# A change to a kernel

A Trainium2 kernel in raw Bass. Each change is traced through the code before it is run; then its result is given, and at the end why.

## The inputs

From the reference program:

~~~python
D_MODEL = 1024
BATCH = 1
SEQ = 256
DEPTH = 2
HEAD_DIM = 64
N_HEADS = D_MODEL // HEAD_DIM
D_MIX = N_HEADS * HEAD_DIM
H_A = N_HEADS // 2
H_B = N_HEADS - H_A
H_C = N_HEADS // 2
H_D = N_HEADS - H_C
D_FF = 256 * ((8 * D_MODEL + 3 * 256 - 1) // (3 * 256))
FFN_RES_WEIGHT = 0.5
Q_BLOCK = 128
MOBA_BLOCK = 256
MOBA_TOPK = 3
MOBA_Q_BLOCK = 64
DILATED_BRANCHES = ((128, 1), (512, 4), (2048, 16))
ROPE_THETA = 10000.0
RMS_EPS = 1e-6
N_EVEN = (DEPTH + 1) // 2
N_ODD = DEPTH // 2
DEPTH_2 = 1
NORM_EPS = 1e-6
PLE_DIM = 256
RW_HEADS = 8
RW_HEAD_DIM = 64
RW_WIDTH = RW_HEADS * RW_HEAD_DIM
RW_DECAY_LORA = 64
RW_ICLR_LORA = 64
RW_GATE_LORA = 128
RW_GN_EPS = 64e-5
RW_COLS = 3 * RW_WIDTH + 2 * RW_DECAY_LORA + 2 * RW_ICLR_LORA + RW_GATE_LORA
MLA_HEADS = 8
MLA_NOPE_DIM = 64
MLA_ROPE_DIM = 32
MLA_V_DIM = 64
MLA_QK_DIM = MLA_NOPE_DIM + MLA_ROPE_DIM
MLA_Q_RANK = 256
MLA_KV_RANK = 128
MLA_COLS = MLA_Q_RANK + MLA_KV_RANK + MLA_ROPE_DIM
N_BRANCHES = 2
def setup_inputs(seed=0):
    out = dict(first_inputs(seed))
    for name, value in second_inputs(seed + 1).items():
        if name != "x":
            out[name + "_2"] = value
    return out
def setup_inputs(seed=0):
    import zlib
    import numpy as np
    out = dict(_drawn_inputs(seed))
    spreads = {}
    factors = {'norm_ffn1': 2.891,
     'g_q_b': 7.936,
     'g_k_b': 8.0,
     'b_f': 3.716,
     'g_q_c': 6.557,
     'g_k_c': 6.888,
     'g_q_d': 8.0,
     'g_k_d': 8.0,
     'norm_ffn2': 3.442,
     'rw_w2_2': 64.0,
     'rw_a0_2': 3.967,
     'rw_k_k_2': 28.072,
     'rw_k_a_2': 8.646,
     'rw_gn_w_2': 26.584,
     'rw_gn_b_2': 64.0,
     'mla_g_qa_2': 8.0,
     'mla_g_kva_2': 5.497,
     'g_ple_2': 63.96,
     'rw_r_k_2': 5.367,
     'g_ffn_2': 8.0,
     'peer_u_2': 2.873}
    for name, (base, spread) in spreads.items():
        noise = np.random.default_rng([zlib.crc32(name.encode()), seed]).standard_normal(out[name].shape)
        drawn = base * np.exp(spread * noise) if base else spread * noise
        out[name] = __import__('jax').numpy.asarray(drawn.astype(out[name].dtype))
    for name, factor in factors.items():
        out[name] = (out[name] * factor).astype(out[name].dtype)
    return out
~~~

## The kernel

This version passes the check below. Parts that the changes do not touch are left out, as marked.

~~~python
from contextlib import ExitStack
import concourse.bass as bass
import numpy as np
from concourse import mybir
F32 = mybir.dt.float32
U32 = mybir.dt.uint32
F32R = mybir.dt.float32r
I32 = mybir.dt.int32
ACT = mybir.ActivationFunctionType
ALU = mybir.AluOpType
AX = mybir.AxisListType
P = 128
T = 256
D = 1024
KC = D // P
# ... lines 16 to 97 left out
    for name, at in VEC.items():
# ... lines 99 to 106 left out
def build(nc, A, out):
    ctx = ExitStack()
    with ctx:
        sb = lambda name, shape, dt=F32: ctx.enter_context(nc.sbuf_tensor(name + "_sb", shape, dt))
# ... lines 111 to 113 left out
        xn = sb("xn", [P, KC, T])
        sq_at = nc.sbuf_base
        sq = sb("sq", [P, KC, T])
        RING = 6
# ... lines 118 to 128 left out
        bank = [ctx.enter_context(nc.psum_tensor(f"bank{b}", [P, 512], F32)) for b in range(8)]
# ... lines 130 to 144 left out
        slot_loaded = [sem(f"slot{i}_loaded") for i in range(RING)]
# ... lines 146 to 150 left out
        full = [sem(f"bank{b}_full") for b in range(8)]
        free = [sem(f"bank{b}_free") for b in range(8)]
        dve_done, act_done, pool_done = sem("dve_done"), sem("act_done"), sem("pool_done")
        named = {}
        def S(name):
            if name not in named:
                named[name] = sem(name)
            return named[name]
# ... lines 159 to 167 left out
        whi = lambda f, kind, g: parts[:, PAIR[kind, half_of(f, g)] :][:, 0:2048]
        wlo = lambda f, kind, g: parts[:, PAIR[kind, half_of(f, g)] + 2048 :][:, 0:2048]
# ... lines 170 to 192 left out
        def place(kind, g):
            if (kind, g) in (("down", 0), ("up", 1)):
                return 3 if kind == "down" else 4
            if kind == "down":
                return 3 * g + 4 if g < GROUPS - 1 else FFN_SLOTS - 1
            return (max(3 * g - 1, 0)) + (kind == "up")
        fill_of, fills = {}, [0] * 8
        def plan(label, b):
            fills[b] += 1
            assert label not in fill_of, label
            fill_of[label] = (b, fills[b])
        def fill_begin(pe, label):
            b, n = fill_of[label]
            if n > 1:
                pe.wait_ge(free[b], n - 1)
            return bank[b]
        def fill_end(ins, label):
            ins.then_inc(full[fill_of[label][0]], 1)
        def take(eng, label):
            b, n = fill_of[label]
            eng.wait_ge(full[b], n)
            return bank[b]
        def give(ins, label):
            ins.then_inc(free[fill_of[label][0]], 1)
        def filled(eng, label):
            b, n = fill_of[label]
            eng.wait_ge(full[b], n)
        def emptied(eng, label):
            b, n = fill_of[label]
# ... lines 222 to 229 left out
        at = {}
# ... lines 231 to 249 left out
        at["pg"] = k; k += 4
# ... lines 251 to 258 left out
        slot = lambda k, *shape: ring[:, k % RING, 0 : int(np.prod(shape))].rearrange("p (k n) -> p k n", k=shape[0])
# ... lines 260 to 309 left out
        def plan_layer(l):
            plan(("rcol", l), 3)
            for s in range(QKV_SLOTS):
                for j, label in enumerate(chunks_of(l, s)):
                    plan(label, 4 + (2 * s + j) % 3)
# ... lines 315 to 431 left out
        DOTS = view(10896, 2, P)
        WT = view(11152, 2, P)
        PEX = view(11408, 2, P)
        ND = 8
        DG = [view(11664 + P * j, P) for j in range(ND)]
        JUNK = [sq[:, 4 * j : 4 * j + 4, :].rearrange("p a b -> p (a b)") for j in range(2)]
        spare = con[:, CON["heads"] : CON["heads"] + 3 * D]
        assert CON["heads"] + 3 * D <= CON["inv"]
        ROW = [view(12688 + 2 * D * j, 2 * D) for j in range(6)] + [spare[:, 0 : 2 * D]]
        HTOK = [spare[:, 2 * D : 3 * D], view(D, D)]
        NR = len(ROW)
        UNITS = [(tb, h) for tb in range(2) for h in range(8)]
        SQSUM = SCR[:, 0, :]
        XG = view(0, KC, P)
        EARLY_HEADS = 3
        BOTH = 2
        ASKED = [(0, 0), (1, 0), (2, 0), (0, 1), (1, 1), (2, 1)] + [(h, BOTH) for h in range(EARLY_HEADS, 8)]
        ask_of = lambda h, tb: (h, tb if h < EARLY_HEADS else BOTH)
        blocks_of = lambda part: (0, 1) if part == BOTH else (part,)
        span_of = lambda part: slice(0, T) if part == BOTH else slice(part * P, (part + 1) * P)
        qp_of = lambda h, part, c: 2 * (ASKED.index((h, part)) % 2) + c
        LATE = {}
        for r, h in ((4, 0), (7, 1), (10, 2)):
            LATE[r], LATE[r + 1], LATE[r + 2] = ("query", h, 1, 0), ("query", h, 1, 1), ("scores", h, 1, 0)
        LATE[13] = ("tokens", 1, 0, 0)
# ... lines 457 to 462 stand in the diff
        SQT = view(6144, 8, P)
# ... lines 464 to 470 stand in the diff
        plan_norm(2)
        plan_norm(3)
        plan_norm(4)
        plan_layer(1)
        plan_norm(5)
        plan_norm(6)
        plan(("u", 18), 6)
        def plan_in2(i):
            for half in range(2):
                plan(("u", 2 * IN2_ORDER[i] + half), 7 - half)
        for i in range(3):
            plan_in2(i)
        plan(("mssq", 0), 4)
        plan(("mssq", 1), 5)
        plan_in2(3)
        for h in range(8):
            plan(("mq", h), h % 4)
        for h in range(8):
            plan(("mk", h), h % 4)
        plan_in2(4)
        for i in range(5, 8):
            plan_in2(i)
        for pair in range(2):
            for d in range(2):
# ... lines 495 to 551 left out
        for tb in range(2):
# ... lines 553 to 565 left out
        for tb in range(2):
# ... lines 567 to 569 left out
            for i in range(2):
                plan(("pg", tb, i), 5 + i)
            plan(("tsum", 9, tb), 7)
        def residual_done(eng, n, pairs=range(4)):
            for m in pairs:
                if n in (1, 3, 4, 6):
                    eng.wait_ge(x_ready, 4 * {1: 0, 3: 1, 4: 2, 6: 3}[n] + m + 1)
                elif n:
# ... lines 578 to 580 left out
        def _(sp):
# ... lines 582 to 586 left out
            def ffn(f):
                gate, up, down = ffn_w[f]
                def part(kind, g, i=0):
                    k = at["ffn", f] + place(kind, g)
                    n0 = i * 512 + g * 256
                    if kind == "down":
                        fetch(k, slot(k, 2, D), down[bass.ds(n0, 256), :].rearrange("(k p) n -> p k n", p=P), i)
                    else:
                        fetch(k, slot(k, KC, 256), rows(gate if kind == "gate" else up)[:, :, bass.ds(n0, 256)], i)
# ... lines 596 to 609 left out
            def square(k0, w, n):
                for s in range(n):
                    fetch(k0 + s, slot(k0 + s, KC, 256), rows(w)[:, :, s * 256 : (s + 1) * 256])
            sp.wait_ge(loaded_x, 16)
            for l, w_in in ((0, A["w_in_ab"][0]), (1, A["w_in_cd"][0])):
                ffn(2 * l)
                for s in range(QKV_SLOTS):
                    n0 = 2 * D + 256 * s if s < 4 else QK_STEPS[s - 4] * P
                    fetch(at["qkv", l] + s, slot(at["qkv", l] + s, KC, 256), rows(w_in)[:, :, n0 : n0 + 256])
# ... lines 619 to 621 left out
            fetch(at["rope"], slot(at["rope"], KC, 64), rows(A["w_rope_2"]))
            def in2(i):
                k, n0 = in2_slot(i), 256 * IN2_ORDER[i]
                fetch(k, slot(k, KC, 256), rows(w2)[:, :, n0 : n0 + 256])
# ... lines 626 to 628 left out
            fetch(k, slot(k, 2, 1024), rows(A["w_qup_2"]))
            fetch(k + 1, slot(k + 1, 1, 1024), rows(A["mla_w_kvup_2"][0]))
            for i in range(IN2_FIRST, IN2_SLOTS):
                in2(i)
            def gate_weights(s):
                k = at["gates", s]
                fetch(k, slot(k, KC, 256), rows(w2)[:, :, 2336 + 256 * s : 2592 + 256 * s])
            def branch_weights(s):
                k, w = at["br", s], (A["w_br_mla_2"][0], A["w_br_rwkv_2"][0])[s // 2]
                fetch(k, slot(k, 4, 512), rows(w)[:, :, s % 2 * 512 : (s % 2 + 1) * 512])
# ... lines 639 to 647 left out
            fetch(k, slot(k, 2, 1024), rows(A["w_ple_proj_2"][0]))
            square(at["pg"], A["w_ple_gate_2"][0], 4)
            for tb in range(2):
                for m in range(4):
                    sp.wait_ge(S("tail_xn"), KC * tail_step(9, tb) + 2 * m + 2)
                    sp.dma_start(rows(out)[:, 2 * m : 2 * m + 2, tokens_of(tb)], xn[:, 2 * m : 2 * m + 2, tokens_of(tb)])\
# ... lines 654 to 656 left out
        def _(pe):
            owed = [0]
            owed_pairs = [0]
            def mm(dst, lhsT, rhs, start, stop_, loose=False):
                return pe.matmul(dst, lhsT, rhs, start=start, stop=stop_, skip_group_check=loose)
# ... lines 662 to 671 left out
            def have(k, i=0):
                pe.wait_ge(slot_loaded[k % RING], 16 * (k // RING + 1) + 16 * i)
# ... lines 674 to 682 left out
            def ffn(f, n):
                base, base_s = CHUNKS * f, SPLIT0["ffn", f]
                def gate_up(c, i):
                    b, s, g = bank[4 + c % 2], c % 2, c // 2
                    if c >= 2:
                        pe.wait_ge(scaled, base + c - 1 + 4 * i)
                    for j, kind in enumerate(("gate", "up")):
                        if s == 0:
                            pe.wait_ge(split_ready, base_s + place(kind, g) + 1 + 6 * i)
                        hi = whi(f, kind, g).rearrange("p (k n) -> p k n", k=KC)
                        lo = wlo(f, kind, g).rearrange("p (k n) -> p k n", k=KC)
# ... lines 694 to 708 left out
                def down(c, i):
# ... lines 710 to 715 left out
                    for m in range(KC):
                        cols = slice(m * P, (m + 1) * P)
                        first, ins = mm3(bank[m // 2][:, (m % 2) * T : (m % 2 + 1) * T], hi[:, cols], lo[:, cols],
# ... lines 719 to 725 left out
                    elif c % 2 == 1:
# ... lines 727 to 741 left out
            def out_ready(l, kk):
                if l == 0:
                    emptied(pe, ("o", 0, kk) if kk < 4 else ("mt", 0, kk - 4))
                elif l == 1:
# ... lines 746 to 748 left out
            def out_early(l, i):
                for kk in OUT_EARLY[l][i]:
                    out_ready(l, kk)
                    for m in range(4, 8):
                        k = at["wo", l] + m // 2
                        first = kk == OUT_EARLY[l][0][0]
                        if first and m % 2 == 0:
                            have(k)
                            fill_begin(pe, ("y", l, m // 2))
                        b = bank[fill_of["y", l, m // 2][0]]
                        ins = mm(b[:, (m % 2) * T : (m % 2 + 1) * T], slot(k, KC, 256)[:, kk, (m % 2) * P : (m % 2 + 1) * P],
# ... lines 760 to 762 left out
            def out_product(l, src, order=range(KC)):
                early = [kk for kks in OUT_EARLY[l] for kk in kks]
                for m in range(KC):
                    if early and m >= 4:
                        k, b = at["wo", l] + m // 2, bank[fill_of["y", l, m // 2][0]]
                        rest = [kk for kk in order if kk not in early]
                        for kk in rest:
                            ins = mm(b[:, (m % 2) * T : (m % 2 + 1) * T], slot(k, KC, 256)[:, kk, (m % 2) * P : (m % 2 + 1) * P],
# ... lines 771 to 778 left out
                    b = fill_begin(pe, ("y", l, m // 2)) if m % 2 == 0 else bank[fill_of["y", l, m // 2][0]]
                    if m % 2 == 0:
                        have(k)
                    for j, kk in enumerate(order):
                        if m == 0:
                            out_ready(l, kk)
                        ins = mm(b[:, (m % 2) * T : (m % 2 + 1) * T], slot(k, KC, 256)[:, kk, (m % 2) * P : (m % 2 + 1) * P],
# ... lines 786 to 855 left out
            def soft(l, n):
                for t in range(2 if l == 1 else 0, n + 4):
# ... lines 858 to 864 left out
                    elif 2 <= t < n + 2:
# ... lines 866 to 883 left out
            def stick_sums(p):
                for e in range(2):
                    b, lg = bank[fill_of["z", 0, p, e][0]], ZL[2 * (p % 2) + e]
# ... lines 887 to 918 left out
            def layer(l):
# ... lines 920 to 922 left out
                for s in range(QKV_SLOTS):
# ... lines 924 to 926 left out
                    for half, label in enumerate(chunks_of(l, s)):
                        b = fill_begin(pe, label)
# ... lines 929 to 940 left out
                        fill_end(ins, label)
# ... lines 942 to 981 left out
            def second_in():
                def rope_key():
                    have(at["rope"])
                    w = slot(at["rope"], KC, 64)
                    b = fill_begin(pe, ("u", 18))
                    for kk in range(KC):
                        pe.wait_ge(xn_ready, KC * 6 + kk + 1)
                        ins = mm(b[64:128, 0:T], w[:, kk, :], xn[:, kk, :], kk == 0, kk == KC - 1)
# ... lines 990 to 1021 left out
            def gate(m):
                k = at["gates", m // 2]
                if m % 2 == 0:
                    have(k)
                b = fill_begin(pe, ("gate", m))
                for kk in range(KC):
                    ins = mm(b[:, 0:T], slot(k, KC, 256)[:, kk, (m % 2) * P : (m % 2 + 1) * P], xn[:, kk, :], kk == 0, kk == KC - 1)
# ... lines 1029 to 1042 left out
            def queries_keys():
                kq = at["mla"]
                wq, wkv = slot(kq, 2, 1024), slot(kq + 1, 1, 1024)
                have(kq)
# ... lines 1047 to 1055 left out
                have(kq + 1)
# ... lines 1057 to 1090 left out
            def values():
                wkv = slot(at["mla"] + 1, 1, 1024)
# ... lines 1093 to 1102 left out
            def branch_part(branch, m):
# ... lines 1104 to 1106 left out
                if m % 4 == 0:
                    have(k)
                for kk in range(4):
                    ins = mm(b[:, 0:T], slot(k, 4, 512)[:, kk, (m % 4) * P : (m % 4 + 1) * P], src[:, kk, :], kk == 0, kk == 3)
# ... lines 1111 to 1249 left out
            def out_block(tb):
                for m in range(KC):
                    k, label = at["wo", 2] + m // 2, ("y", 2, 2 * tb + m // 4)
                    b = fill_begin(pe, label) if m % 4 == 0 else bank[fill_of[label][0]]
                    if tb == 0 and m % 2 == 0:
                        have(k)
                    for kk in range(KC):
                        if tb + m == 0:
                            pe.wait_ge(S("merged"), kk + 1)
                        ins = mm(b[:, (m % 4) * P : (m % 4 + 1) * P], slot(k, KC, 256)[:, kk, (m % 2) * P : (m % 2 + 1) * P],
                                 MG[:, kk, tokens_of(tb)], kk == 0, kk == KC - 1)
                        if kk == 0:
                            release(ins)
                    if m % 4 == 3:
                        fill_end(ins, label)
# ... lines 1265 to 1275 left out
            def experts():
                def scores(h, part):
# ... lines 1278 to 1280 left out
                    for tb in blocks_of(part):
                        for c in range(2):
                            at_ = (2 * tb + c) * P
                            ins = mm(b[:, at_ : at_ + P], QP[:, qp_of(h, part, c), tokens_of(tb)], KEYS[:, 2 * h + c, :], True, True)
                    fill_end(ins, ("sc", h, part))
                def query(h, part, c):
                    k = at["wq"] + h
                    if c == 0 and part != 1:
                        have(k)
                    b, cols = fill_begin(pe, ("pq", h, part, c)), span_of(part)
                    for kk in range(KC):
                        if h + c == 0 and part < BOTH:
                            pe.wait_ge(S("xn7_ready"), KC * part + kk + 1)
                        ins = mm(b[:, cols], slot(k, KC, 256)[:, kk, c * P : (c + 1) * P], xn[:, kk, cols], kk == 0, kk == KC - 1)
# ... lines 1295 to 1303 left out
                def tokens(tb):
                    for i in range(2):
                        b = fill_begin(pe, ("htok", 2 * tb + i))
                        for k in range(4):
                            ins = pe.transpose(b[:, k * P : (k + 1) * P], xn[:, 4 * i + k, tokens_of(tb)], ident)
# ... lines 1309 to 1311 left out
                def projection(first):
                    k = at["pp"]
                    if first == 0:
                        have(k)
                        pe.wait_ge(S("p_loaded"), 16)
                    for m in range(first, first + 4):
                        b = fill_begin(pe, ("pp", m))
                        for kk in range(2):
                            ins = mm(b[:, 0:T], slot(k, 2, 1024)[:, kk, m * P : (m + 1) * P], PIN[:, kk, :], kk == 0, kk == 1)
                            if m + kk == first:
                                release(ins)
                        fill_end(ins, ("pp", m))
                    owed[0] += first == 4
                def weighted_rows(u):
                    tb, h = UNITS[u]
                    for e in range(16):
                        n = 16 * u + e
                        pe.wait_ge(S("diag_ready"), n + 1)
                        for half in range(2):
                            b = bank[2 * tb + half]
                            ins = mm(b[:, :], DG[n % ND], ROW[n % NR][:, D + 512 * half : D + 512 * half + 512],
                                     h + e == 0, h == 7 and e == 15)
                            if half == 0:
                                release(ins)
                        ins.then_inc(S("row_used"), 1)
                        if n in LATE:
                            kind, m, part, c = LATE[n]
                            if kind == "query":
# ... lines 1340 to 1345 stand in the diff
                                projection(m)
                def back(tb):
                    for i in range(2):
                        b = fill_begin(pe, ("back", tb, i))
                        pe.wait_ge(S(f"sums_out{i}"), tb + 1)
                        for m in range(4):
                            ins = pe.transpose(b[:, m * P : (m + 1) * P], ACC[tb][:, (4 * i + m) * P : (4 * i + m + 1) * P], ident)
                        fill_end(ins, ("back", tb, i))
                def square_sums(n, tb):
# ... lines 1355 to 1375 stand in the diff
                    def product(m, kk):
                        k = at["pg"] + m // 2
                        return mm(b[m // 4][:, (m % 4) * P : (m % 4 + 1) * P], slot(k, KC, 256)[:, kk, (m % 2) * P : (m % 2 + 1) * P],
                                  xn[:, kk, tokens_of(tb)], kk == 0 and m % 4 == 0, kk == KC - 1, loose=True)
                    pe.wait_ge(S("tail_xn"), KC * tail_step(8, tb) + 4)
                    for kk in range(4):
                        for m in range(8):
                            product(m, kk)
                    sums = fill_begin(pe, ("tsum", 8, tb))
                    pe.wait_ge(S("squares_added"), 1)
                    fill_end(mm(sums[:, 0:P], C("ones", P), SQSUM, True, True), ("tsum", 8, tb))
                    pe.wait_ge(S("tail_xn"), KC * tail_step(8, tb) + 8)
                    for i in range(2):
                        for m in range(4 * i, 4 * i + 4):
                            for kk in range(4, KC):
                                ins = product(m, kk)
                        fill_end(ins, ("pg", tb, i))
                pe.wait_ge(S("keys_loaded"), 16)
                queries(0, 0)
                queries(1, 0)
                tokens(0)
                out_block(1)
                queries(2, 0)
                norm_block(1)
                for u in range(16):
                    weighted_rows(u)
                    if u == 8:
# ... lines 1403 to 1410 stand in the diff
                last_side_gate()
                square_sums(9, 1)
            pe.wait_ge(loaded_c, 16)
            for l in range(2):
                ffn(2 * l, 3 * l)
                layer(l)
                ffn(2 * l + 1, 3 * l + 2)
            norm(6)
            second_in()
            latent()
            recurrence()
            branches_out()
            out_block(0)
            norm_block(0)
            experts()
        @block.scalar
        def _(act):
            chain = Chain(act_done)
            act.dma_start(xT[:, :, :], rows(A["xT"])).then_inc(loaded_x, 16)
            act.dma_start(con[:, 0:NFIRST], A["con"][:, 0:NFIRST]).then_inc(loaded_c, 16)
            act.dma_start(vec[:, :], A["vec"]).then_inc(loaded_v, 16)
            act.wait_ge(loaded_x, 16)
            act.wait_ge(loaded_c, 16)
            act.wait_ge(loaded_v, 16)
            def high(f, kind, g, i=0):
                k = at["ffn", f] + place(kind, g)
                act.wait_ge(slot_loaded[k % RING], 16 * (k // RING + 1) + 16 * i)
                order = 3 * (g - (1 if kind == "down" else 2)) + {"gate": 1, "up": 2, "down": 3}[kind]
                if order > 0 or f == 2:
                    act.wait_ge(pair_used, SPLIT0["ffn", f] + order + 6 * i)
                act.activation(whi(f, kind, g), ring[:, k % RING, :], ACT.Copy).then_inc(hi_ready, 1)
# ... lines 1442 to 1453 left out
            def norm(n):
# ... lines 1455 to 1459 left out
                act.preload_act_table_set("natural_log_exp_and_others")
# ... lines 1461 to 1481 left out
            def ffn(f, n):
# ... lines 1483 to 1489 left out
                def chunk(c, i=0):
# ... lines 1491 to 1495 left out
                    for kind, g in splits_after(c):
                        high(f, kind, g, i)
# ... lines 1498 to 1544 left out
            def stick_keep(p):
                zl = [ZL[2 * (p % 2) + e] for e in range(2)]
                for e in range(2):
                    act.wait_ge(S("z_ready"), 2 * p + e + 1)
                    act.activation(zl[e], bank[fill_of["z", 0, p, e][0]][:, 0:384], ACT.Abs).then_inc(S("abs_ready"), 1)
# ... lines 1550 to 1559 left out
            def layer(l):
                if l == 0:
                    act.wait_ge(S("masks_loaded"), 16)
                act.preload_act_table_set("natural_log_exp_and_others")
# ... lines 1564 to 1577 left out
                for s in range(QKV_SLOTS):
# ... lines 1579 to 1588 left out
                    if 0 <= s - 4 < n:
                        for label in chunks_of(l, s):
                            emptied(act, label)
# ... lines 1592 to 1613 left out
            def second_in():
                for k in range(KC):
                    act.wait_ge(xn_ready, KC * 6 + k + 1)
                    act.activation(x2h[:, k, :], xn[:, k, :], ACT.Copy).then_inc(S("x2h_ready"), 1)
# ... lines 1618 to 1685 left out
                act.preload_act_table_set("natural_log_exp_and_others")
# ... lines 1687 to 1713 left out
            def recurrence():
# ... lines 1715 to 1756 left out
                act.preload_act_table_set("natural_log_exp_and_others")
# ... lines 1758 to 1777 left out
            def experts():
# ... lines 1779 to 1789 left out
                    for c in range(2):
                        query_out(h, part, c)
                    scores_out(h, part)
                def tokens_out(tb):
                    for i in range(2):
                        b = take(act, ("htok", 2 * tb + i))
                        give(act.activation(HTOK[tb][:, i * 512 : (i + 1) * 512], b[:, 0:512], ACT.Copy), ("htok", 2 * tb + i))
                def squares7(tb):
                    for i in range(2):
                        emptied(act, ("y", 2, 2 * tb + max(i, tb)))
                        act.activation(SQ7[tb][:, QUAD[i], :], xT[:, QUAD[i], tokens_of(tb)], ACT.Square).then_inc(S("squares7"), 1)
                def root7(tb):
                    b = take(act, ("ssq7", tb))
                    give(act.activation(std[:, tokens_of(tb)], b[:, 0:P], ACT.Ln, bias=eps(0), scale=1.0 / D), ("ssq7", tb))
                    emptied(act, ("ssq7", tb))
                    act.activation(rstd[:, tokens_of(tb)], std[:, tokens_of(tb)], ACT.Exp, scale=-0.5).then_inc(S("rstd7_ready"), 1)
                def sums_out(tb, halves=range(2)):
                    act.wait_ge(S("row_used"), 128 * (tb + 1))
                    for half in halves:
                        act.activation(ACC[tb][:, 512 * half : 512 * half + 512], bank[2 * tb + half][:, :],
                                       ACT.Copy).then_inc(S(f"sums_out{half}"), 1)
                def squares(n, tb):
                    for i in range(2):
                        if n == 8:
                            emptied(act, ("back", tb, i))
# ... lines 1815 to 1822 stand in the diff
                    act.activation(rstd[:, tokens_of(tb)], std[:, tokens_of(tb)], ACT.Exp, scale=-0.5).then_inc(S("tail_rstd"), 1)
                def side_gates(tb):
                    act.preload_act_table(ACT.Sigmoid)
                    for i in range(2):
                        b = take(act, ("pg", tb, i))
                        give(act.activation(GATE[:, QUAD[i], :], b[:, 0:512].rearrange("p (a t) -> p a t", a=4), ACT.Sigmoid), ("pg", tb, i))
                act.preload_act_table_set("natural_log_exp_and_others")
                squares7(0)
                root7(0)
                queries_out(0, 0)
                queries_out(1, 0)
                tokens_out(0)
                def chances(u):
                    tb, h = UNITS[u]
                    act.preload_act_table(ACT.Exp)
                    act.wait_ge(S("best_known"), u + 1)
                    act.activation(PEX[:, tb, 16 * h : 16 * h + 16], BV[:, tb, h, :], ACT.Exp, bias=NEGM[:, u : u + 1],
                                   accum_out=SUMX[:, u : u + 1]).then_inc(S("gate_exp_ready"), 1)
                    act.preload_act_table(ACT.Gelu)
                chances(0)
                act.preload_act_table_set("natural_log_exp_and_others")
                squares7(1)
                queries_out(2, 0)
                root7(1)
                act.preload_act_table(ACT.Gelu)
                for u, (tb, h) in enumerate(UNITS):
                    act.wait_ge(S("chances_known"), u + 1)
                    for e in range(16):
                        n = 16 * u + e
                        row = slice(16 * h + e, 16 * h + e + 1)
                        other = True
                        if (u, e) == (8, 8):
                            sums_out(0)
                        elif (u, e) == (9, 12):
                            squares(8, 0)
                        elif (u, e) == (10, 8):
                            root_of(8, 0)
                        elif (u, e) == (13, 8):
# ... lines 1861 to 1868 stand in the diff
                            act.preload_act_table(ACT.Gelu)
                        act.wait_ge(S("u_used"), n + 1)
                        act.activation(WT[:, tb, row], DOTS[:, tb, row], ACT.Gelu).then_inc(S("gelu_ready"), 1)
                        act.wait_ge(S("gelu_ready"), n + 1)
                        act.activation(WT[:, tb, row], WT[:, tb, row], ACT.Copy, scale=PEX[:, tb, row]).then_inc(S("weight_ready"), 1)
                        act.wait_ge(S("weight_ready"), n + 1)
                        if n >= ND:
                            act.wait_ge(S("row_used"), n - ND + 1)
                        act.activation(DG[n % ND], ident, ACT.Copy, scale=WT[:, tb, row]).then_inc(S("diag_ready"), 1)
                        if n - 1 in LATE:
                            kind, first, part, c = LATE[n - 1]
                            if kind == "query":
                                query_out(first, part, c)
                            elif kind == "scores":
# ... lines 1883 to 1897 stand in the diff
                    act.activation(GATE[:, QUAD[i], :], GATE[:, QUAD[i], :], ACT.Sigmoid).then_inc(S("last_gate"), 1)
                squares(9, 1)
                root_of(9, 1)
            for l in range(2):
                norm(3 * l)
                ffn(2 * l, 3 * l)
                norm(3 * l + 1)
                layer(l)
                norm(3 * l + 2)
                ffn(2 * l + 1, 3 * l + 2)
            norm(6)
            second_in()
            latent()
            recurrence()
            experts()
        @block.vector
        def _(dve):
            chain = Chain(dve_done)
            link = lambda ins: chain.link(dve, ins)
            dve.wait_ge(loaded_x, 16)
            dve.wait_ge(loaded_c, 16)
            dve.wait_ge(loaded_v, 16)
            def low(f, kind, g, i=0):
                k = at["ffn", f] + place(kind, g)
                dve.wait_ge(hi_ready, SPLIT0["ffn", f] + place(kind, g) + 1 + 6 * i)
                dve.tensor_tensor(wlo(f, kind, g), ring[:, k % RING, :], whi(f, kind, g), ALU.subtract).then_inc(split_ready, 1)
# ... lines 1924 to 1927 left out
            def norm(n):
# ... lines 1929 to 1932 left out
                for k in range(KC):
                    dve.scalar_tensor_tensor(out=xn[:, k, :], in0=xT[:, k, :], scalar=V(name, c0 + k), in1=rstd[:, :],
# ... lines 1935 to 1945 left out
            def ffn(f, n):
# ... lines 1947 to 1955 left out
                def chunk(c, i=0):
# ... lines 1957 to 1960 left out
                    dve.tensor_tensor(GU[c % 2][:, :, :], bank[4 + c % 2][:, :].rearrange("p (a b) -> p a b", a=2),
# ... lines 1962 to 1966 left out
                    for kind, g in splits_after(c):
                        low(f, kind, g, i)
# ... lines 1969 to 1980 left out
                for m in range(4):
                    dve.wait_ge(y_ready, 4 * f + m + 1)
                    xs = xT[:, 2 * m : 2 * m + 2, :].rearrange("p a b -> p (a b)")
                    dve.scalar_tensor_tensor(out=xs, in0=bank[m][:, :], scalar=0.5, in1=xs, op0=ALU.mult,
# ... lines 1985 to 1989 left out
            def residual(label, n=None):
                for m in range(4):
                    b = take(dve, (*label, m))
                    xs = xT[:, 2 * m : 2 * m + 2, :].rearrange("p a b -> p (a b)")
                    give(dve.tensor_tensor(xs, xs, b[:, :], ALU.add), (*label, m))
# ... lines 1995 to 2033 left out
            def stick_relu(p):
                for e in range(2):
                    dve.wait_ge(S("abs_ready"), 2 * p + e + 1)
                    link_later = dve.tensor_scalar(ZR[2 * (p % 2) + e], bank[fill_of["z", 0, p, e][0]][:, 0:384], 0.0, 0.125, ALU.max, ALU.mult)
# ... lines 2038 to 2130 left out
            def second_in():
# ... lines 2132 to 2135 left out
                for k in range(KC):
                    dve.wait_ge(S("x2h_ready"), k + 1)
                    dve.tensor_tensor(xl[:, k, :], xn[:, k, :], x2h[:, k, :], ALU.subtract).then_inc(S("x2_ready"), 1)
# ... lines 2139 to 2333 left out
            def residual_block(tb):
                for i in range(2):
                    b = take(dve, ("y", 2, 2 * tb + i))
                    xs = xT[:, QUAD[i], tokens_of(tb)]
                    give(dve.tensor_tensor(xs, xs, b[:, :].rearrange("p (a t) -> p a t", a=4), ALU.add), ("y", 2, 2 * tb + i))
            def norm_block(tb):
                name, c0 = norm_g[7]
                dve.wait_ge(S("rstd7_ready"), tb + 1)
                for k in range(KC):
                    dve.scalar_tensor_tensor(out=xn[:, k, tokens_of(tb)], in0=xT[:, k, tokens_of(tb)], scalar=V(name, c0 + k),
                                             in1=rstd[:, tokens_of(tb)], op0=ALU.mult, op1=ALU.mult).then_inc(S("xn7_ready"), 1)
# ... lines 2345 to 2383 left out
                for half in range(2):
                    ins = dve.tensor_reduce((E0, E1)[half], EQ[:, half, :, :], AX.X, ALU.add)
                link(ins)
            def rows_of(u):
                tb, h = UNITS[u]
                link(dve.scalar_tensor_tensor(out=E0, in0=E0, scalar=float(N_KEYS), in1=E1, op0=ALU.mult, op1=ALU.add))
                dve.tensor_scalar(EIDX[:, tb, 16 * h : 16 * h + 16], E0, float(N_KEYS * N_KEYS - 1), None, ALU.min).then_inc(S("rows_known"), 1)
                dve.tensor_scalar(NEGM[:, u : u + 1], BV[:, tb, h, 0:1], -1.0, None, ALU.mult).then_inc(S("best_known"), 1)
            def experts():
                def best(u):
                    tb, h = UNITS[u]
                    emptied(dve, ("sc", *ask_of(h, tb)))
                    best_keys(tb, [h])
                    best_sums(tb, [h])
                    rows_of(u)
                def chances(u):
                    tb, h = UNITS[u]
                    es = slice(16 * h, 16 * h + 16)
                    dve.wait_ge(S("gate_exp_ready"), u + 1)
                    link(dve.reciprocal(RINV[:, u : u + 1], SUMX[:, u : u + 1]))
                    dve.tensor_scalar(PEX[:, tb, es], PEX[:, tb, es], RINV[:, u : u + 1], None, ALU.mult).then_inc(S("chances_known"), 1)
                def back(tb):
                    for i in range(2):
                        b = take(dve, ("back", tb, i))
                        xs = xT[:, QUAD[i], tokens_of(tb)]
# ... lines 2409 to 2415 stand in the diff
                def last_back():
                    tb, c0 = 1, VEC["g_ple_2"]
                    for i in range(2):
                        b = take(dve, ("back", tb, i))
                        xs = xT[:, QUAD[i], tokens_of(tb)]
                        give(dve.tensor_tensor(xs, xs, b[:, 0:512].rearrange("p (a t) -> p a t", a=4), ALU.add), ("back", tb, i))
# ... lines 2422 to 2430 stand in the diff
                        give(dve.tensor_tensor(GATE[:, QUAD[i], :], b[:, 0:512].rearrange("p (a t) -> p a t", a=4),
                                               rstd[:, tokens_of(tb)].unsqueeze(1).broadcast_to([P, 4, P]), ALU.mult), ("pg", tb, i))
                        dve.wait_ge(S("last_gate"), i + 1)
                        link(dve.tensor_tensor(GATE[:, QUAD[i], :], GATE[:, QUAD[i], :], PLE[:, QUAD[i], tokens_of(tb)], ALU.mult))
                        xs = xT[:, QUAD[i], tokens_of(tb)]
                        dve.tensor_tensor(xs, xs, GATE[:, QUAD[i], :], ALU.add).then_inc(S("tail_x"), 1)
# ... lines 2437 to 2443 stand in the diff
                def side(tb):
                    for i in range(2):
                        emptied(dve, ("pg", tb, i))
                        for m in range(4):
                            emptied(dve, ("pp", 4 + m))
                        link(dve.tensor_tensor(GATE[:, QUAD[i], :], GATE[:, QUAD[i], :], PLE[:, QUAD[i], tokens_of(tb)], ALU.mult))
                        xs = xT[:, QUAD[i], tokens_of(tb)]
                        dve.tensor_tensor(xs, xs, GATE[:, QUAD[i], :], ALU.add).then_inc(S("tail_x"), 1)
                residual_block(0)
                norm_block(0)
                best(0)
                best(1)
                chances(0)
                residual_block(1)
                for j in range(2):
                    emptied(dve, ("htok", j))
                for u, (tb, h) in enumerate(UNITS):
                    for e in range(16):
                        n = 16 * u + e
                        if n == 2:
                            norm_block(1)
                        if n == 128:
                            for j in (2, 3):
                                emptied(dve, ("htok", j))
                        dve.wait_ge(S(f"row{n % NR}_loaded"), 16 * (n // NR + 1))
                        if n >= 2:
                            dve.wait_ge(S("u_used"), n - 1)
                        dve.tensor_tensor_reduce(JUNK[n % 2], ROW[n % NR][:, 0:D], HTOK[tb], 1.0, 0.0, ALU.mult, ALU.add,
                                                 DOTS[:, tb, 16 * h + e : 16 * h + e + 1]).then_inc(S("u_used"), 1)
                        if u == 9 and e == 4:
                            back(0)
                        if u == 11 and e == 8:
# ... lines 2476 to 2483 stand in the diff
                            if e == 7:
                                emptied(dve, ("sc", *ask_of(UNITS[u + 2][1], UNITS[u + 2][0])))
                                best_keys(UNITS[u + 2][0], [UNITS[u + 2][1]])
                            if e == 11:
                                best_sums(UNITS[u + 2][0], [UNITS[u + 2][1]])
                                rows_of(u + 2)
                dve.wait_ge(S("row_used"), 256)
                dve.tensor_copy(ACC[1][:, 0:512], bank[2][:, :]).then_inc(S("sums_out0"), 1)
                last_back()
            for l in range(2):
                ffn(2 * l, 3 * l)
                layer(l)
                ffn(2 * l + 1, 3 * l + 2)
            norm(6)
            second_in()
            latent()
            recurrence()
            branches_out()
            experts()
        @block.gpsimd
        def _(pool):
            chain = Chain(pool_done)
            link = lambda ins: chain.link(pool, ins)
            def keep_before(buf, sem_):
                for a in (0, T):
# ... lines 2509 to 2568 left out
def kernel(**inputs):
# ... lines 2570 to 2591 left out
    aps = {
        name: nc.dram_tensor(name, a.shape, mybir.dt.from_np(a.dtype), kind="ExternalInput").ap()
        for name, a in arrays.items()
    }
    out = nc.dram_tensor("out", (D, T), F32, kind="ExternalOutput").ap()
# ... lines 2597 to 2599 left out
~~~

## The check

Each version is built for the chip and then run in the instruction-level simulator with its race detector on. The run must end, and the outputs must be finite and agree with the reference within bounds. A version can fail by a data race, a semaphore race, a deadlock, NaN or inf, wrong values, a read of memory that it has not written, or a refusal by the build. The simulator fills memory that was never written with NaN and refuses most reads of bytes that still belong to an earlier tile. The race detector takes semaphore waits and drains, with what follows from them, as order. Queue order serves between TensorE's matmuls and transposes, except in the row-tile case below; on another engine it does not order a compute instruction's write after an earlier compute instruction's read, whatever the distance. It also counts as data races, when nothing orders them, two engines on one PSUM bank and 32-partition quadrant, reads included; two matmuls from different row tiles of one tiling mode into one bank and quadrant; and two Pool instructions in which different Q7 cores both read or both write the same 16 partitions, the cores being counted from each operand's start partition. A wait on an engine's compute instruction covers its earlier compute instructions. Most reads of SBUF or PSUM bytes last written under another tensor's name are refused, padding included.

## Change 1, to the kernel above

~~~diff
--- before.py
+++ after.py
@@ -457,6 +457,8 @@
         for r, h in ((15, 3), (26, 4), (42, 5), (58, 6), (74, 7)):
             LATE[r], LATE[r + 3], LATE[r + 4] = ("query", h, BOTH, 0), ("query", h, BOTH, 1), ("scores", h, BOTH, 0)
         LATE[90], LATE[96] = ("ple", 0, 0, 0), ("ple", 4, 0, 0)
+        for m in range(KC):
+            LATE[192 + 2 * m] = ("side", m, 0, 0)
         PIN = view(25216, 2, T)
         KEYS = view(25728, 16, P)
         PLE = view(25728, 8, T)
@@ -464,7 +466,8 @@
         GATE = view(3072, 8, P)
         QUAD = [slice(0, 4), slice(4, 8)]
         tokens_of = lambda tb: slice(tb * P, (tb + 1) * P)
-        tail_step = lambda n, tb: 2 * tb + n - 8
+        tail_step = lambda n, tb: 2 * (n - 8) + tb
+        squares_step = lambda n, tb: 2 * tb + n - 8
         plan_norm(0)
         plan_norm(1)
         plan_layer(0)
@@ -1340,6 +1343,8 @@
                                 query(m, part, c)
                             elif kind == "scores":
                                 scores(m, part)
+                            elif kind == "side":
+                                side_strip(0, m)
                             elif kind == "tokens":
                                 tokens(m)
                             else:
@@ -1355,21 +1360,21 @@
                     b = fill_begin(pe, ("tsum", n, tb))
                     for k in range(KC):
                         if k % 4 == 0:
-                            pe.wait_ge(S("tail_squares"), 2 * tail_step(n, tb) + k // 4 + 1)
+                            pe.wait_ge(S("tail_squares"), 2 * squares_step(n, tb) + k // 4 + 1)
                         ins = mm(b[:, 0:P], C("ones", P), SQT[:, k, :], k == 0, k == KC - 1)
                     fill_end(ins, ("tsum", n, tb))
-                def side_gate(tb, i):
-                    b = fill_begin(pe, ("pg", tb, i))
-                    for m in range(4 * i, 4 * i + 4):
-                        k = at["pg"] + m // 2
-                        if m % 2 == 0:
-                            have(k)
-                        for kk in range(KC):
-                            if m == 0:
-                                pe.wait_ge(S("tail_xn"), KC * tail_step(8, tb) + kk + 1)
-                            ins = mm(b[:, (m % 4) * P : (m % 4 + 1) * P], slot(k, KC, 256)[:, kk, (m % 2) * P : (m % 2 + 1) * P],
-                                     xn[:, kk, tokens_of(tb)], kk == 0, kk == KC - 1)
-                    fill_end(ins, ("pg", tb, i))
+                def side_strip(tb, m):
+                    label, k = ("pg", tb, m // 4), at["pg"] + m // 2
+                    b = fill_begin(pe, label) if m % 4 == 0 else bank[fill_of[label][0]]
+                    if m % 2 == 0:
+                        have(k)
+                    for kk in range(KC):
+                        if m == 0:
+                            pe.wait_ge(S("tail_xn"), KC * tail_step(8, tb) + kk + 1)
+                        ins = mm(b[:, (m % 4) * P : (m % 4 + 1) * P], slot(k, KC, 256)[:, kk, (m % 2) * P : (m % 2 + 1) * P],
+                                 xn[:, kk, tokens_of(tb)], kk == 0, kk == KC - 1)
+                    if m % 4 == 3:
+                        fill_end(ins, label)
                 def last_side_gate():
                     tb = 1
                     b = [fill_begin(pe, ("pg", tb, i)) for i in range(2)]
@@ -1403,8 +1408,6 @@
                         back(0)
                     if u == 9:
                         square_sums(8, 0)
-                    if u in (11, 12):
-                        side_gate(0, u - 11)
                     if u == 14:
                         square_sums(9, 0)
                 back(1)
@@ -1815,8 +1818,9 @@
                         else:
                             act.wait_ge(S("tail_x"), 2 * tb + i + 1)
                         act.activation(SQT[:, QUAD[i], :], xT[:, QUAD[i], tokens_of(tb)], ACT.Square).then_inc(S("tail_squares"), 1)
-                def root_of(n, tb):
-                    act.preload_act_table_set("natural_log_exp_and_others")
+                def root_of(n, tb, load=True):
+                    if load:
+                        act.preload_act_table_set("natural_log_exp_and_others")
                     b = take(act, ("tsum", n, tb))
                     give(act.activation(std[:, tokens_of(tb)], b[:, 0:P], ACT.Ln, bias=eps(0), scale=1.0 / D), ("tsum", n, tb))
                     emptied(act, ("tsum", n, tb))
@@ -1861,8 +1865,6 @@
                             side_gates(0)
                         elif (u, e) == (14, 12):
                             squares(9, 0)
-                        elif (u, e) == (15, 8):
-                            root_of(9, 0)
                         else:
                             other = False
                         if other:
@@ -1883,15 +1885,16 @@
                                 scores_out(first, part)
                             elif kind == "tokens":
                                 tokens_out(first)
-                            else:
+                            elif kind == "ple":
                                 for m in range(first, first + 4):
                                     b = take(act, ("pp", m))
                                     give(act.activation(PLE[:, m, :], b[:, 0:T], ACT.Copy), ("pp", m))
                         if e == 12 and u < 15:
                             chances(u + 1)
                 sums_out(1, [1])
+                root_of(9, 0)
                 squares(8, 1)
-                root_of(8, 1)
+                root_of(8, 1, False)
                 act.preload_act_table(ACT.Sigmoid)
                 for i in range(2):
                     emptied(act, ("pg", 1, i))
@@ -2409,7 +2412,7 @@
                         give(dve.tensor_tensor(xs, xs, b[:, 0:512].rearrange("p (a t) -> p a t", a=4), ALU.add), ("back", tb, i))
                 def normed(n, tb):
                     name, c0 = norm_g[n]
-                    dve.wait_ge(S("tail_rstd"), tail_step(n, tb) + 1)
+                    dve.wait_ge(S("tail_rstd"), squares_step(n, tb) + 1)
                     for k in range(KC):
                         dve.scalar_tensor_tensor(out=xn[:, k, tokens_of(tb)], in0=xT[:, k, tokens_of(tb)], scalar=V(name, c0 + k),
                                                  in1=rstd[:, tokens_of(tb)], op0=ALU.mult, op1=ALU.mult).then_inc(S("tail_xn"), 1)
@@ -2422,9 +2425,10 @@
                         emptied(dve, ("back", tb, i))
                         dve.tensor_tensor(xn[:, QUAD[i], tokens_of(tb)], xs, vec[:, c0 + 4 * i : c0 + 4 * i + 4].unsqueeze(2).broadcast_to([P, 4, P]),
                                           ALU.mult).then_inc(S("tail_xn"), 4)
-                    dve.wait_ge(S("tail_squares"), 2 * tail_step(8, tb) + 2)
+                    dve.wait_ge(S("tail_squares"), 2 * squares_step(8, tb) + 2)
                     dve.tensor_reduce(SQSUM, SQT.rearrange("p k t -> p t k"), AX.X, ALU.add).then_inc(S("squares_added"), 1)
-                    dve.wait_ge(S("tail_rstd"), tail_step(8, tb) + 1)
+                    normed(9, 0)
+                    dve.wait_ge(S("tail_rstd"), squares_step(8, tb) + 1)
                     final = VEC["g_final_2"]
                     for i in range(2):
                         b = take(dve, ("pg", tb, i))
@@ -2437,7 +2441,7 @@
                         dve.wait_ge(S("tail_x"), 2 * tb + i + 1)
                         link(dve.tensor_tensor(XG[:, QUAD[i], :], xs, vec[:, final + 4 * i : final + 4 * i + 4].unsqueeze(2).broadcast_to([P, 4, P]),
                                                ALU.mult))
-                    dve.wait_ge(S("tail_rstd"), tail_step(9, tb) + 1)
+                    dve.wait_ge(S("tail_rstd"), squares_step(9, tb) + 1)
                     for i in range(2):
                         dve.tensor_tensor(xn[:, QUAD[i], tokens_of(tb)], XG[:, QUAD[i], :],
                                           rstd[:, tokens_of(tb)].unsqueeze(1).broadcast_to([P, 4, P]), ALU.mult).then_inc(S("tail_xn"), 4)
@@ -2476,8 +2480,6 @@
                             normed(8, 0)
                         if u == 14 and e == 4:
                             side(0)
-                        if u == 15 and e == 12:
-                            normed(9, 0)
                         if e == 14 and u < 15:
                             chances(u + 1)
                         if u + 2 < 16:
~~~

### Trace

1. Hunks in order.
   - LATE gains `("side", m, 0, 0)` at rows 192, 194, ..., 206.
   - `tail_step` becomes 2(n-8)+tb, and `squares_step` keeps the old formula.
   - `weighted_rows` gets a "side" arm calling `side_strip(0, m)`.
   - `square_sums` waits through `squares_step`; `side_gate` becomes `side_strip`, on the `pg` banks 5 and 6.
   - The calls after u=11 and u=12 go.
   - `root_of` gets `load`; the scalar call at (15, 8) goes, and `root_of(9, 0)` now follows `sums_out(1, [1])`.
   - The scalar LATE `else` becomes `elif kind == "ple"`.
   - `normed` and `last_back` wait through `squares_step`; `normed(9, 0)` moves from (15, 12) into `last_back`.

2. Tables. `tail_step`: (8,0)=0, (8,1)=1, (9,0)=2, (9,1)=3. `squares_step`: (8,0)=0, (9,0)=1, (8,1)=2, (9,1)=3. The first must match the order of `tail_xn`, the second that of `tail_squares` and `tail_rstd`.

3. `tail_xn` on vector: `normed(8, 0)` adds 8 (to 8). In `last_back` the two `.then_inc(S("tail_xn"), 4)` give 12 and 16. `normed(9, 0)` adds 8 (to 24), and the last loop gives 28 and 32.
   - `side_strip` m=0 waits 0+kk+1, so 1..8.
   - `last_side_gate` waits 8+4=12 and 8+8=16, exactly the two quads of block 1.
   - The sync engine waits `KC * tail_step(9, tb) + 2 * m + 2`: tb=0 gives 18, 20, 22, 24; tb=1 gives 26, 28, 30, 32. At 18, chunks 0 and 1 of block 0 are written; at 26 the count can only come from the first final quad, chunks 0..3.
   - All increments come from one engine. Every count matches its data.

4. `tail_squares` on scalar: squares(8,0) to 2, squares(9,0) to 4, squares(8,1) to 6, squares(9,1) to 8. `square_sums(9, 0)` waits 3 and 4; `square_sums(9, 1)` waits 7 and 8; `last_back` waits 2*2+2=6. `tail_rstd`: root(8,0)=1, root(9,0)=2, root(8,1)=3, root(9,1)=4. Vector waits 1, 2, 3, 4 in the same order. These agree.

5. Does a strip inside `weighted_rows` damage an open sum? At n=192..206, tb=1, so the rows accumulate in `bank[2 * tb + half]`, banks 2 and 3. The strips write banks 5 and 6. The Trainium skill's PSUM page says a first matmul clears the bits of its own 2 KiB bank only, so banks 2 and 3 keep theirs. Within bank 5, strip m finishes kk=0..7 before strip m+1 starts with kk==0, and its columns are disjoint; a completed strip needs its bits no more. The interleaving is harmless.

6. Strip bookkeeping. m=0 and m=4 call `fill_begin`; m=3 (n=198) and m=7 (n=206) call `fill_end`. m=1..3 use `bank[fill_of[label][0]]` without a new fill. One fill per label remains, in the old order 5 then 6, and no other LATE key lies at or above 100, so no other printed fill falls among the strips. `have(k)` is called for m=0, 2, 4, 6, once per slot. The exact plan lines 553 to 565 are left out, but the relative order against back(0), tsum(8,0) and tsum(9,0) is unchanged. The strips carry no release, and neither did the removed code; the pg slots serve again for block 1.

7. Could a strip deadlock? At n=192 TensorE needs `tail_xn` 8. Vector issues `normed(8, 0)` at (11, 8), n=184, after `tail_rstd` 1 from scalar at (10, 8), n=168. That root needs tsum(8,0), issued by TensorE after u=9 with squares from scalar at (9, 12). None of these needs row 192. Scalar takes both pg fills in `side_gates(0)` at (13, 8), n=216; TensorE needs only diagonals through n=206 for them, already issued. Vector `side(0)` at n=228 follows. The chain advances. The first gate's weight slots are wanted no earlier than before: the old first gate stood after row 191, the new one after row 192.

8. Scalar side of LATE. At n=193, `n - 1` is 192 and kind is "side". The chain falls through query, scores, tokens and "ple", doing nothing. Had the old `else` stood, it would have taken a pp label; the new test shuts that off. On TensorE the "side" arm precedes the projecting `else`.

9. SQT reuse. The removed (15, 8) call included `take(act, ("tsum", 9, 0))`, which protected SQT from `squares(8, 1)` while TensorE still read squares(9,0). `root_of(9, 0)` now stands directly before `squares(8, 1)` and makes that same take, so the overwrite is ordered. Later `squares(9, 1)` overwrites SQT after waiting on `tail_x` 3 and 4, issued by vector behind its `tensor_reduce` of SQT.

10. Bank 7. TensorE's `fill_begin(pe, ("tsum", 8, 1))` needs tsum(9,0) freed. Scalar frees it in `root_of(9, 0)`, reached after `row_used` 256. TensorE completes all rows and back(1) first; `last_side_gate` needs `tail_xn` 12, which vector gives from back(1) alone. Scalar then emptied back(1), squares, raising `tail_squares` to 6. Vector reduces and raises `squares_added`, TensorE finishes tsum(8,1), and `root_of(8, 1, False)` follows. Vector's `normed(9, 0)` needs only `tail_rstd` 2, already before squares(8,1) in scalar order. No cycle appears.

11. Data under the moved `normed(9, 0)`. It reads xT block 0, last written by `side(0)` with `tail_x`; scalar waited on those for squares(9,0), leading to `tail_rstd` 2, which vector waits on. It reads rstd block 0, written by `root_of(9, 0)`. root_of(8,1) and root_of(9,1) write only block 1 columns. It overwrites xn block 0, last read by the strips; `side(0)` executed `emptied(dve, ("pg", tb, i))` for both fills, after their completion. TensorE meanwhile reads `xn[:, kk, tokens_of(1)]`, disjoint columns. The earlier rstd reader `normed(8, 0)` precedes the `tail_x` that leads to the new root.

12. Removed vector wait at (15, 12): did anything lean on `tail_rstd` 2 there? The next printed operations are row products guarded by `u_used` and loads, then `row_used` 256 before ACC[1] and bank 2. That wait covers all scalar diagonals. ACC[1] is unaffected by SQT.

13. Activation tables: `root_of(9, 0)` loads the log/exp set. Squares then run under it, as `squares7` does, and Ln and Exp in `root_of(8, 1, False)` use it with no other preload between. Sigmoid is preloaded afterwards. `root_of(9, 1)` uses the default load.

14. Weighing: no printed line yields a fault. The riskiest new access is the late write of xn block 0 together with the deferred SQT overwrite; `emptied(dve, ("pg", tb, i))` closes the former and `take` in `root_of(9, 0)` the latter. Remaining doubt lies in left-out uses of `tail_step` or LATE. The forecast is a pass.

Verdict before the run: it passes the check (chance of passing: 90 in 100).

### Result

The version passed the check. It also gave the right result on a Trainium2 chip.

## Why change 1 passed

A near version deadlocked:

~~~text
DeadlockException: Deadlock detected!
simulate(): machine quiescent with 29 timeline(s) still parked — deadlock:
  core 0 I-10209: parked on SemWait { wait: SyncWait { sync_type: semaphore, id: 133, ant_name: Some("bank7_free"), wait_mode: sem_ge_imm, wait_value: Some(89), wait_reg: None }, receive_overhead_ns: 12 }
  core 0 I-13970: parked on SemWait { wait: SyncWait { sync_type: semaphore, id: 125, ant_name: Some("bank7_full"), wait_mode: sem_ge_imm, wait_value: Some(90), wait_reg: None }, receive_overhead_ns: 8 }
[cut]
~~~

From that version to this one:

~~~diff
--- before.py
+++ after.py
@@ -1819,6 +1819,7 @@
                             act.wait_ge(S("tail_x"), 2 * tb + i + 1)
                         act.activation(SQT[:, QUAD[i], :], xT[:, QUAD[i], tokens_of(tb)], ACT.Square).then_inc(S("tail_squares"), 1)
-                def root_of(n, tb):
-                    act.preload_act_table_set("natural_log_exp_and_others")
+                def root_of(n, tb, load=True):
+                    if load:
+                        act.preload_act_table_set("natural_log_exp_and_others")
                     b = take(act, ("tsum", n, tb))
                     give(act.activation(std[:, tokens_of(tb)], b[:, 0:P], ACT.Ln, bias=eps(0), scale=1.0 / D), ("tsum", n, tb))
@@ -1892,7 +1893,7 @@
                             chances(u + 1)
                 sums_out(1, [1])
+                root_of(9, 0)
                 squares(8, 1)
-                root_of(8, 1)
-                root_of(9, 0)
+                root_of(8, 1, False)
                 act.preload_act_table(ACT.Sigmoid)
                 for i in range(2):
@@ -2412,5 +2413,5 @@
                 def normed(n, tb):
                     name, c0 = norm_g[n]
-                    dve.wait_ge(S("tail_rstd"), tail_step(n, tb) + 1)
+                    dve.wait_ge(S("tail_rstd"), squares_step(n, tb) + 1)
                     for k in range(KC):
                         dve.scalar_tensor_tensor(out=xn[:, k, tokens_of(tb)], in0=xT[:, k, tokens_of(tb)], scalar=V(name, c0 + k),
@@ -2428,4 +2429,5 @@
                     dve.tensor_reduce(SQSUM, SQT.rearrange("p k t -> p t k"), AX.X, ALU.add).then_inc(S("squares_added"), 1)
                     normed(9, 0)
+                    dve.wait_ge(S("tail_rstd"), squares_step(8, tb) + 1)
                     final = VEC["g_final_2"]
                     for i in range(2):
@@ -2440,5 +2442,5 @@
                         link(dve.tensor_tensor(XG[:, QUAD[i], :], xs, vec[:, final + 4 * i : final + 4 * i + 4].unsqueeze(2).broadcast_to([P, 4, P]),
                                                ALU.mult))
-                    dve.wait_ge(S("tail_rstd"), tail_step(9, tb) + 1)
+                    dve.wait_ge(S("tail_rstd"), squares_step(9, tb) + 1)
                     for i in range(2):
                         dve.tensor_tensor(xn[:, QUAD[i], tokens_of(tb)], XG[:, QUAD[i], :],
~~~

The easiest place to break is bank 7 at the tail. `("tsum", 9, 0)` and `("tsum", 8, 1)` are consecutive fills of it. On TensorE, `fill_begin` for the second waits until the first has been given back; on ScalarE only `root_of(9, 0)` gives it back. The code decides the case: an engine that gives back a bank's older fill must do so before it waits for the newer one.

The near version called `root_of(8, 1)` first. Its `take` waited for `bank7_full` 90, while TensorE, at the `fill_begin` of `("tsum", 8, tb)` in `last_side_gate`, waited for `bank7_free` 89. The message shows both waits and names no engines; fill 89 is likely `("tsum", 9, 0)` and fill 90 `("tsum", 8, 1)`. The freeing call stood behind the parked one, so neither could move.

Here `root_of(9, 0)` comes before `squares(8, 1)` and `root_of(8, 1, False)`. It needs only squares and a sum issued earlier, so it completes and frees the bank. Its `take` also orders TensorE's last read of `SQT` before `squares(8, 1)` overwrites it, but both versions have that order without it: `sums_out(1, [1])` waits for `row_used` 256, and TensorE issues the last rows after `square_sums(9, 0)`. The `tail_rstd` order became 1 for (8,0), 2 for (9,0), 3 for (8,1), 4 for (9,1), which is what `squares_step(n, tb) + 1` waits for.

The trace in hindsight. The forecast was right. Step 10 decided it: `("tsum", 8, 1)` needs the bank freed, and `root_of(9, 0)` does so before anything waits for the new fill. Steps 9 and 14 closed the overwrite of `SQT` with the same `take`; that order holds, but the `take` is not what it depends on, since the wait for `row_used` 256 in `sums_out(1, [1])` already covers TensorE's reads. The recount of `tail_xn` (8, 16, 24, 32), `tail_squares` (2, 4, 6, 8) and `tail_rstd` (1 to 4) agrees with steps 3 and 4, and rows 168, 184, 216 and 228 with step 7. Step 6 rested partly on left-out plan lines and step 14 left open unseen uses of `tail_step`; the pass settles both for the check, and the chip run gave the right result.

To carry over. When a call that frees a PSUM bank is moved later on an engine's queue, list that bank's fills in order and check that the engine gives back each one that it frees before it waits for the next. Check also whether a buffer overwrite relied on the moved call's wait; for `SQT` here the earlier wait for `row_used` 256 was enough.
